# A change to a kernel

A Trainium2 kernel in raw Bass. Each change is traced through the code before it is run; then its result is given, and at the end why.

## The inputs

From the reference program:

~~~python
D_MODEL = 2048
BATCH = 1
SEQ = 256
DEPTH = 1
EPS = 1e-6
CHUNK = 128
A_GROUPS = 8
A_WIDTH = 1024
A_GROUP_DIM = A_WIDTH // A_GROUPS
B_WIDTH = 1024
SHORT_CONV = 3
ATTN_HEADS = 8
ATTN_HEAD_DIM = 128
C_WIDTH = ATTN_HEADS * ATTN_HEAD_DIM
IDX_HEADS = 16
IDX_HEAD_DIM = 64
TOPK_MAX = 256
Q_BLOCK = 128
NUM_BUCKETS = 32
MAX_DISTANCE = 128
NEG_INF = -1e30
SECTION_SIZES = (
    A_WIDTH, A_WIDTH, A_WIDTH,
    B_WIDTH, B_WIDTH, B_WIDTH, B_WIDTH,
    C_WIDTH, C_WIDTH, C_WIDTH, C_WIDTH,
    IDX_HEADS * IDX_HEAD_DIM, IDX_HEAD_DIM, IDX_HEADS,
    D_MODEL, D_MODEL, D_MODEL,
)
IN_COLS = 18512
kernel_name = "hybrid_gated_sgu_shortconv_dsa"
_drawn_inputs = setup_inputs
def setup_inputs(seed: int = 0) -> dict:
    key = jax.random.key(seed)
    ks = jax.random.split(key, 14)
    f32 = jnp.float32
    nrm = lambda k, shape, s: jax.random.normal(k, shape, f32) * s
    return {
        "x": nrm(ks[0], (BATCH, SEQ, D_MODEL), 1.0),
        "norm_g": 1.0 + nrm(ks[1], (DEPTH, D_MODEL), 0.02),
        "w_in": nrm(ks[2], (DEPTH, D_MODEL, IN_COLS), D_MODEL ** -0.5),
        "a_ws": nrm(ks[3], (DEPTH, A_GROUPS, CHUNK, CHUNK), CHUNK ** -0.5),
        "a_b": 1.0 + nrm(ks[4], (DEPTH, A_GROUPS, CHUNK), 0.1),
        "b_conv": nrm(ks[5], (DEPTH, SHORT_CONV, B_WIDTH), SHORT_CONV ** -0.5),
        "p_a": nrm(ks[6], (DEPTH, A_WIDTH, D_MODEL), A_WIDTH ** -0.5),
        "p_b": nrm(ks[7], (DEPTH, B_WIDTH, D_MODEL), B_WIDTH ** -0.5),
        "p_c": nrm(ks[8], (DEPTH, C_WIDTH, D_MODEL), C_WIDTH ** -0.5),
        "w_o": nrm(ks[9], (DEPTH, D_MODEL, D_MODEL), D_MODEL ** -0.5),
        "rel_bias": nrm(ks[10], (NUM_BUCKETS, ATTN_HEADS), 0.5),
        "final_g": 1.0 + nrm(ks[11], (D_MODEL,), 0.02),
    }
def setup_inputs(seed=0):
    import zlib
    import numpy as np
    out = dict(_drawn_inputs(seed))
    spreads = {}
    factors = {'norm_g': 3.01, 'final_g': 8.444, 'a_b': 5.079, 'rel_bias': 4.338}
    for name, (base, spread) in spreads.items():
        noise = np.random.default_rng([zlib.crc32(name.encode()), seed]).standard_normal(out[name].shape)
        drawn = base * np.exp(spread * noise) if base else spread * noise
        out[name] = __import__('jax').numpy.asarray(drawn.astype(out[name].dtype))
    for name, factor in factors.items():
        out[name] = (out[name] * factor).astype(out[name].dtype)
    return out
~~~

## The kernel

This version passes the check below. Parts that the changes do not touch are left out, as marked.

~~~python
from contextlib import ExitStack
import concourse.bass as bass
from concourse import mybir
F32 = mybir.dt.float32
F32R = mybir.dt.float32r
ACT = mybir.ActivationFunctionType
ALU = mybir.AluOpType
AX_X = mybir.AxisListType.X
P = 128
SEQ = 256
D = 2048
T = SEQ // P
KD = D // P
WIDTH = 1024
KW = WIDTH // P
HEADS = 8
IDX_HEADS = 16
IDX_DIM = 64
TOPK = 64
# ... lines 20 to 25 stand in the diff
TAKEN = -3e38
SCALE = float(P) ** -0.5
WARM_UP = 14
PIECES = [(0, 256), (256, 512), (512, 1024), (1024, 1536), (1536, 2048)]
N = 512
RING = 4
KS = 2
# ... lines 33 to 56 left out
CH1, CH2, CH3, CH4, CH5, CH6, CH7, CHP, CHO = 0, 4, 12, 14, 18, 26, 34, 36, 48
Q, K, V, BG, BX, BZ = 0, 2, 4, 6, 8, 10
EARLY = 12
CZ, IQ, BC, AZ, YB, AU, AV, GB, GC, GA = 0, 2, 2, 2, 2, 4, 6, 6, 10, 14
KEEP = 18
# ... lines 62 to 67 stand in the diff
    x_v = x[0].rearrange("(t p) d -> p t d", p=P)
    out_v = out[0].rearrange("(t p) d -> p t d", p=P)
    with ExitStack() as ctx:
        def sb(name, shape, dt=F32):
            return ctx.enter_context(nc.sbuf_tensor(name, shape, dt))
        def sem(name):
            return ctx.enter_context(nc.semaphore(name))
# ... lines 75 to 79 left out
        guard = nc.sbuf_tensor("early", [P, T, EARLY * N], F32)
        early = guard.__enter__()
        guard.__exit__(None, None, None)
        yh = sb("yh", [P, 3 * KW, SEQ], F32R)
        yl = sb("yl", [P, 3 * KW, SEQ], F32R)
        keep = sb("keep", [P, T, KEEP * N])
        ws_t = sb("ws_t", [P, KW, P])
        ident = sb("ident", [P, P])
        flip_s = sb("flip_s", [P, P])
        ik_t = sb("ik_t", [P, SEQ])
        iw = sb("iw", [P, T, IDX_HEADS])
        ab_t = sb("ab_t", [P, KW])
        conv_t = sb("conv_t", [P, TAPS, KW])
        stats = sb("stats", [P, 48])
        psum = ctx.enter_context(nc.psum_tensor("psum", [P, 8, N], F32))
        acc = [psum[:, t] for t in range(T)]
        bank = [psum[:, 2 + i] for i in range(6)]
        acc_p = [[psum[:, T * b + t] for t in range(T)] for b in range(3)]
        bank_m = [psum[:, 6 + i] for i in range(2)]
        def section(buf, slot, n=2):
            return buf[:, :, slot * N:(slot + n) * N]
        def chunk(buf, slot, t):
            return buf[:, t, bass.ds(slot * N, N)]
        def block(buf, slot, i):
# ... lines 104 to 109 stand in the diff
        g_t = early[:, 1, 2 * N:2 * N + KD]
        one = early[:, 1, 3 * N:3 * N + 1]
        one_root = early[:, 1, 3 * N + 1:3 * N + 2]
        ikw_acc = psum[0:IKW, 2, 0:SEQ]
# ... lines 114 to 120 left out
        onehot = early[0:BUCKETS, 0, 2560:2560 + SKEW]
        rel = early[0:BUCKETS, 0, 3072:3072 + HEADS]
        table = early[0:HEADS, 0, 3584:3584 + SKEW]
        iw_n = early[:, 0, 4096:4096 + T * IDX_HEADS]
        iw_s = early[IDX_DIM:IKW, 0, 4608:4608 + SEQ]
        bias = keep[:, 0, 8 * N:12 * N].rearrange("p (h s) -> p h s", h=HEADS)
# ... lines 127 to 143 stand in the diff
        part = section(keep, 1, 1)
        x_o = section(keep, 2, 4)
        fg_all = keep[:, 0, 10 * N:14 * N]
# ... lines 147 to 150 left out
        x_loaded = [sem(f"x_loaded{i}") for i in range(len(PIECES))]
# ... lines 152 to 157 left out
        tile0_done = sem("tile0_done")
        evac = [sem(f"evac{t}") for t in range(T)]
        sq_done, var_done, root_done = sem("sq_done"), sem("var_done"), sem("root_done")
        norm_step = sem("norm_step")
        const_ready, gt_done, gt_ready = sem("const_ready"), sem("gt_done"), sem("gt_ready")
        diag_ready, row_done, ik_ready = sem("diag_ready"), sem("row_done"), sem("ik_ready")
        xt_done, hh_ready, hl_ready = sem("xt_done"), sem("hh_ready"), sem("hl_ready")
        iws_ready, iwt_done, iw_ready = sem("iws_ready"), sem("iwt_done"), sem("iw_ready")
# ... lines 166 to 182 stand in the diff
        xo_ready = [sem(f"xo_ready{t}") for t in range(T)]
        xf_ready, inv_ready, stored = sem("xf_ready"), sem("inv_ready"), sem("stored")
        y_ready = [sem(f"y_ready{n}") for n in ("_vector", "_scalar")]
        half_done, y_stored = sem("half_done"), sem("y_stored")
        rest_ready, last_ready = sem("rest_ready"), sem("last_ready")
        block_ = ctx.enter_context(nc.Block())
        @block_.sync
        def _(sp):
# ... lines 191 to 217 left out
            first = SUB1 + 2 * SUB
            for col, count in PHASE1[1:] + PHASE2 + PHASE3 + PHASE4 + PHASE5 + PHASE6 + PHASE7:
# ... lines 220 to 222 left out
                first += SUB * count
            with sp.Fori(0, 4) as j:
                for b in range(3):
# ... lines 226 to 232 stand in the diff
                for g in range(SUB):
                    load(SUBO + SUB * j + g, (SUB1 + g) % RING, KS * g, w_o_v, N * j)
            sp.wait_ge(merge_ready, 4 * T)
            sp.dma_start(fg_all, final_g.unsqueeze(0).to_broadcast([P, D])).then_inc(fg_loaded, 16)
            for i in range(2):
                half = slice(i * WIDTH, (i + 1) * WIDTH)
                sp.wait_ge(y_ready[i], 2)
                sp.dma_start(out_v[:, 0, half], y_out[:, 0, half]).then_inc(stored, 16)
# ... lines 241 to 246 left out
        def _(pool):
            pool.memset(ident[:], 0.0).then_inc(ident_ready, 1)
            pool.wait_ge(ident_ready, 1)
            pool.affine_select(out=ident[:], in_=ident[:], compare_op=ALU.not_equal, fill=1.0, base=0,
                               pattern=[[-1, P]], channel_multiplier=1).then_inc(ident_ready, 1)
            pool.wait_ge(x_loaded[2], 16)
            pool.dma_start(rel, rel_bias).then_inc(small_loaded, 16)
            pool.dma_start(small[0:KW], a_b[0]).then_inc(small_loaded, 16)
            pool.dma_start(small[KW:KW + TAPS * KW], b_conv[0].rearrange("r (k c) -> (r k) c", c=P)).then_inc(small_loaded, 16)
            pool.dma_start(onehot, buckets).then_inc(small_loaded, 16)
            pool.dma_start(flip_s[:], flip).then_inc(small_loaded, 16)
            pool.dma_start(ws_s.rearrange("p (g s) -> p g s", g=KW), a_ws[0].rearrange("g t s -> t g s")).then_inc(small_loaded, 16)
# ... lines 259 to 281 stand in the diff
                    c = slice(j * N, (j + 1) * N)
                    pool.wait_ge(xo_ready[t], j + 1)
                    pool.tensor_tensor(y_out[:, t, c], x_o[:, t, c], fg_all[:, c], ALU.mult).then_inc(xf_ready, 1)
        @block_.scalar
        def _(act):
            def split(n, slot, turn, width=KS * N):
                act.wait_ge(raw_loaded[slot], 16 * (turn + 1))
# ... lines 289 to 298 left out
            def square(t, i):
                half = slice(i * WIDTH, (i + 1) * WIDTH)
# ... lines 301 to 353 left out
            act.copy(iw[:], bank[5][:, 0:T * IDX_HEADS].rearrange("p (t h) -> p t h", t=T)).then_inc(iw_ready, 1)
            act.wait_ge(table_stored, 16)
            def relus(i):
                act.wait_ge(index_done, i + 1)
                act.wait_ge(score_step, 4 * i + 1)
                for h in range(2):
# ... lines 360 to 372 stand in the diff
                        move(CH2 + c, chunk(early, c, 0))
                    split_ahead(SUB2, c, SUB, g)
            index_chunk(0, False, False)
# ... lines 376 to 385 left out
            with act.Fori(0, 4) as c:
                for g in range(SUB):
                    if g == SUB - 1:
                        move(CH4 + c, chunk(early, BX + c, 0))
                    split_ahead(SUB4, c, SUB, g)
# ... lines 391 to 415 stand in the diff
                        move(CH5 + c, chunk(keep, AZ + c, 0))
                    split_ahead(SUB5, c, SUB, g)
            for c in range(3):
# ... lines 419 to 421 left out
            act.wait_ge(evac[1], CH6)
            act.wait_ge(evac[0], CH6)
            act.activation(section(keep, AZ), section(keep, AZ), ACT.Silu).then_inc(silu_ready, 1)
# ... lines 425 to 435 stand in the diff
            for c in range(3):
                mixing_chunk(c)
            with act.Fori(3, 8) as c:
                mixing_chunk(c)
# ... lines 440 to 456 stand in the diff
            act.wait_ge(evac[0], CHP)
            act.wait_ge(evac[1], CHP)
            def high_merged(j, i):
                act.wait_ge(mt_done, 2 * j + i + 1)
                act.copy(hh[:, bass.ds(4 * j + 2 * i, 2)], bank_m[i].rearrange("p (k t) -> p k t", k=2)).then_inc(mh_ready, 1)
            def outputs(j, first):
                for n in range(3 * SUBP):
                    if n % SUBP == 0:
                        gate = (GC, GA, GB)[n // SUBP]
                        here = keep[:, :, bass.ds((gate + j) * N, N)]
# ... lines 467 to 501 left out
            for i in (2, 3):
                here = y_out[:, 0, i * N:(i + 1) * N]
# ... lines 504 to 514 left out
        def _(dve):
# ... lines 516 to 574 left out
            def scores(i):
                for h in range(2):
                    dve.wait_ge(relu_ready, 2 * i + h + 1)
                    for t, s in enumerate((slice(0, P), slice(P, 384))):
                        if t == 0:
# ... lines 580 to 587 stand in the diff
                        move(0, SUB2 + SUB * c + g, chunk(early, c, 1))
# ... lines 589 to 604 stand in the diff
                    dve.wait_ge(top_step, 2 * n + 1)
                    dve.match_replace(score[:, s], top8[:, t], score[:, s], TAKEN).then_inc(top_step, 1)
# ... lines 607 to 610 left out
            dve.tensor_scalar(mask, score, 0.5 * TAKEN, NEG, ALU.is_gt, ALU.mult).then_inc(mask_ready, 1)
# ... lines 612 to 616 left out
            dve.wait_ge(evac[0], CH5)
            dve.wait_ge(evac[1], CH5)
# ... lines 619 to 625 stand in the diff
                                         bias_m[:, bass.ds(v, 1)].rearrange("p a s -> p (a s)"),
                                         ALU.mult, ALU.add).then_inc(soft_step, 1)
                dve.wait_ge(soft_step, 4 * v + 1)
                dve.reduce_max(tmp2[:, 0:1], logit[:, 0:P], AX_X).then_inc(soft_step, 1)
# ... lines 630 to 714 stand in the diff
                    split_ahead(SUB7, c, SUB, g)
            def low_merged(j, i):
                dve.wait_ge(mh_ready, 2 * j + i + 1)
                here = bass.ds(4 * j + 2 * i, 2)
                dve.tensor_tensor(hl[:, here], bank_m[i].rearrange("p (k t) -> p k t", k=2), hh[:, here].bitcast(F32),
                                  ALU.subtract).then_inc(ml_ready, 1)
            def outputs(j, first):
                for n in range(3 * SUBP):
                    if n in (2, 3) and not first:
                        low_merged(j - 1, n - 2)
                    if n % SUBP == SUBP - 1:
                        b = n // SUBP
                        gate = (GC, GA, GB)[b]
                        dst = merged if b == 0 else part
# ... lines 729 to 743 left out
            def residual(j, t):
                here = x_o[:, t, bass.ds(j * N, N)]
# ... lines 746 to 823 left out
        def _(pe):
# ... lines 825 to 841 left out
            def transpose(dst, src, order=ident):
                return pe.transpose(dst, src, order[:])
# ... lines 844 to 858 left out
            def first_product():
# ... lines 860 to 870 left out
                for j in range(KS):
                    for t in range(T):
                        mm = pe.matmul(acc[t], hl[:, j, t * P:(t + 1) * P], w_h[:, j], start=False, stop=False)
# ... lines 874 to 882 left out
            for k in range(KD):
# ... lines 884 to 889 left out
                mm = pe.matmul(ikw_acc, w_h, hl[:, k], start=False, stop=k == KD - 1)
# ... lines 891 to 898 left out
            for i in range(2):
                for j in range(4):
                    mm = transpose(bank[2 + i][:, j * P:(j + 1) * P], ws_s[:, (4 * i + j) * P:(4 * i + j + 1) * P])
# ... lines 902 to 904 left out
            for t in range(T):
                mm = pe.transpose(bank[5][:, t * IDX_HEADS:(t + 1) * IDX_HEADS], iw_s[:, t * P:(t + 1) * P],
                                  ident[IDX_DIM:IKW, IDX_DIM:IKW])
            mm.then_inc(iwt_done, 1)
            with pe.Fori(1, 4) as c:
                for g in range(SUB):
                    product(SUB1 + SUB * c + g, (SUB1 + g) % RING, g, g == SUB - 1, hh, hl, KS * g, CH1 + c, free=evac)
# ... lines 912 to 938 stand in the diff
                for g in range(SUB):
                    product(SUB3 + SUB * c + g, (SUB1 + g) % RING, g, g == SUB - 1, hh, hl, KS * g, CH3 + c, free=evac)
            with pe.Fori(0, 4) as c:
# ... lines 942 to 987 stand in the diff
                attention_chunk(c)
            def mixing_chunk(c):
                i = first_visit(c)
# ... lines 991 to 1029 stand in the diff
                    for k in range(2):
                        for t in range(T):
                            mm = transpose(bank_m[i][:, (2 * k + t) * P:(2 * k + t + 1) * P],
                                           merged[:, t, (2 * i + k) * P:(2 * i + k + 1) * P])
                    mm.then_inc(mt_done, 1)
# ... lines 1035 to 1062 left out
            for i in range(2):
                cols, dst = slice(i * SEQ, (i + 1) * SEQ), psum[:, i, 0:SEQ]
                for k in range(RING * KS, KD):
                    slot, j = (SUB1 + k // KS) % RING, k % KS
# ... lines 1067 to 1069 left out
                    mm = pe.matmul(dst, hl[:, k, P:], w_h, start=False, stop=k == KD - 1)
                    if i == 1 and k % KS == KS - 1:
                        mm.then_inc(sub_used, 1)
                if i == 0:
# ... lines 1074 to 1082 stand in the diff
    eye = np.eye(P, dtype=np.float32)
    dist = np.maximum(SEQ - 1 - np.arange(SKEW), 0)
    exact = BUCKETS // 2
# ... lines 1086 to 1092 stand in the diff
    from concourse.bass_utils import run_bass_kernel_spmd
    nc = bacc.Bacc("TRN2", target_bir_lowering=False, num_devices=1)
    arrays = {name: np.ascontiguousarray(inputs[name]) for name in _INS}
# ... lines 1096 to 1101 left out
~~~

## The check

Each version is built for the chip and then run in the instruction-level simulator with its race detector on. The run must end, and the outputs must be finite and agree with the reference within bounds. A version can fail by a data race, a semaphore race, a deadlock, NaN or inf, wrong values, a read of memory that it has not written, or a refusal by the build. The simulator fills memory that was never written with NaN and refuses most reads of bytes that still belong to an earlier tile.

## Change 1, to the kernel above

~~~diff
--- before.py
+++ after.py
@@ -20,6 +20,8 @@
 BUCKETS = 32
 MAX_DISTANCE = 128
 TAPS = 3
+TURN = 32
+QUARTERS = P // TURN
 SKEW = 3 * P
 EPS = 1e-6
 NEG = -1e30
@@ -62,6 +64,9 @@
 def trunk(nc, x, norm_g, w_in, a_ws, a_b, b_conv, p_a, p_b, p_c, w_o, rel_bias, final_g,
           flip, buckets, out):
     table_dram = nc.dram_tensor("bias_table", (HEADS, SKEW), F32).ap()
+    iq_away, prob_away = (nc.dram_tensor(f"{n}_away", (P, w), F32).ap() for n, w in (("iq", SEQ), ("prob", 384)))
+    qk_away, cg_away = (nc.dram_tensor(f"{n}_away", (P, 2 * SEQ), F32).ap() for n in ("qk", "cg"))
+    yc_away, ya_away = (nc.dram_tensor(f"{n}_away", (T, P, P), F32).ap().rearrange("t c s -> c t s") for n in ("yc", "ya"))
     rows = lambda w: w.rearrange("(k p) n -> p k n", p=P)
     w_in_v, w_o_v = rows(w_in[0]), rows(w_o[0])
     p_v = [rows(p_c[0]), rows(p_a[0]), rows(p_b[0])]
@@ -104,6 +109,18 @@
             return buf[:, :, bass.ds(slot * N + i * P, P)]
         def blk(ap):
             return ap.rearrange("p (a c) -> p a c", c=P)
+        def blocks(ap):
+            return ap.rearrange("p t (j b) -> p t j b", b=TURN)
+        def turned(ap):
+            return ap.rearrange("p (j b t) -> p t j b", j=QUARTERS, b=TURN)
+        def mirrored(ap):
+            return turned(ap)[:, :, :, ::-1]
+        def by_token(ap):
+            return ap.rearrange("p (c t) -> p t c", c=P)
+        def branch_pair(i):
+            slot, first = ((CZ, 0), (AU, KW), (YB, 2 * KW))[i // 4]
+            k = 2 * (i % 4)
+            return first + k, keep[:, :, slot * N + k * P:slot * N + (k + 2) * P].rearrange("p t (k c) -> p k t c", c=P)
         x_s = section(keep, 4, 4)
         squared = section(keep, 0, 4)
         g_s = early[0:KD, 1, N:N + P]
@@ -127,17 +144,26 @@
         bias_m = keep[:, 0, 12 * N:18 * N].rearrange("p (h s) -> p h s", h=HEADS)
         score = keep[:, 0, 4 * N:4 * N + 384]
         relu = keep[:, 0, 5 * N:5 * N + 768].rearrange("p (h s) -> p h s", h=2)
-        iq_s = keep[:, 1, 4 * N:4 * N + SEQ].rearrange("p (t c) -> p t c", t=T)
-        iq_t = keep[:, 1, 5 * N:5 * N + SEQ]
+        iq_b = keep[:, 1, 4 * N:4 * N + SEQ]
+        iq_x = keep[:, 1, 5 * N:5 * N + SEQ]
+        iq_t = by_token(iq_x)
         mask = keep[:, 1, 6 * N:6 * N + 384]
         top8 = stats[:, 0:16].rearrange("p (b c) -> p b c", b=2)
-        qk_s = keep[:, 1, 12 * N:13 * N].rearrange("p (w t c) -> p w t c", w=2, t=T)
-        qk_t = keep[:, 1, 13 * N:14 * N]
+        qk_b = keep[:, 1, 12 * N:13 * N]
+        qk_x = keep[:, 1, 13 * N:14 * N]
+        qk_t = by_token(qk_x)
         logit = keep[:, 1, 14 * N:14 * N + 384]
         prob = keep[:, 1, 15 * N:15 * N + 384]
-        prob_t = keep[:, 1, 16 * N:16 * N + 384]
+        prob_x = keep[:, 1, 16 * N:16 * N + 384]
+        prob_t = by_token(prob_x)
+        prob_b = keep[:, 1, 17 * N:17 * N + 384]
         nmax, rowsum, rrow = stats[:, 16:18], stats[:, 18:20], stats[:, 20:22]
-        cg_s = early[:, 0, 0:N].rearrange("p (w t c) -> p w t c", w=2, t=T)
+        yc_b = early[:, 0, 10 * N:10 * N + SEQ].rearrange("p (t c) -> p t c", t=T)
+        ya_b = early[:, 0, 10 * N + SEQ:11 * N].rearrange("p (t c) -> p t c", t=T)
+        cg_b = early[:, 0, 11 * N:12 * N]
+        cg_x = early[:, 1, 10 * N:11 * N]
+        cg_t = by_token(cg_x)
+        cx = early[:, 1, 11 * N:11 * N + SEQ]
         conv_y = early[:, 0, N:N + SEQ]
         wsg = early[:, 0, 2 * N:2 * N + P]
         merged = section(keep, 0, 1)
@@ -166,17 +192,21 @@
         small_done, small_ready, ws_masked = sem("small_done"), sem("small_ready"), sem("ws_masked")
         table_done, table_ready, table_stored = sem("table_done"), sem("table_ready"), sem("table_stored")
         bias_loaded, iwn_ready, iwf_done = sem("bias_loaded"), sem("iwn_ready"), sem("iwf_done")
-        iq_ready, iqt_done, iqt_ready = sem("iq_ready"), sem("iqt_done"), sem("iqt_ready")
+        iq_turned, iq_landed = sem("iq_turned"), sem("iq_landed")
         index_done, relu_ready, score_step = sem("index_done"), sem("relu_ready"), sem("score_step")
         score_masked, top_step, mask_ready, bias_masked = sem("score_masked"), sem("top_step"), sem("mask_ready"), sem("bias_masked")
         silu_ready, gate_step = sem("silu_ready"), sem("gate_step")
-        qk_ready, qkt_done, qkt_ready, logit_done = sem("qk_ready"), sem("qkt_done"), sem("qkt_ready"), sem("logit_done")
-        soft_step, prob_ready, probt_done, probt_ready = sem("soft_step"), sem("prob_ready"), sem("probt_done"), sem("probt_ready")
+        qk_turned, qk_landed, logit_done = sem("qk_turned"), sem("qk_landed"), sem("logit_done")
+        soft_step, prob_ready, prob_turned, prob_landed = sem("soft_step"), sem("prob_ready"), sem("prob_turned"), sem("prob_landed")
         pv_done, yc_step = sem("pv_done"), sem("yc_step")
         rrow_ready, norm_prob = sem("rrow_ready"), sem("norm_prob")
-        cg_ready, cgt_done, conv_step = sem("cg_ready"), sem("cgt_done"), sem("conv_step")
+        cg_turned, cg_landed, cx_ready = sem("cg_turned"), sem("cg_landed"), sem("cx_ready")
+        conv_step = sem("conv_step")
+        spilled = sem("spilled")
+        yc_turned, yc_landed = sem("yc_turned"), sem("yc_landed")
+        ya_turned, ya_landed = sem("ya_turned"), sem("ya_landed")
         wsg_ready, mix_done, ya_ready = sem("wsg_ready"), sem("mix_done"), sem("ya_ready")
-        yt_done, yh_ready, yl_ready = sem("yt_done"), sem("yh_ready"), sem("yl_ready")
+        yh_ready, yl_ready = sem("yh_ready"), sem("yl_ready")
         sig_ready, merge_step, merge_ready = sem("sig_ready"), sem("merge_step"), sem("merge_ready")
         mt_done, mh_ready, ml_ready = sem("mt_done"), sem("mh_ready"), sem("ml_ready")
         xo_loaded, fg_loaded, ssq_ready = sem("xo_loaded"), sem("fg_loaded"), sem("ssq_ready")
@@ -226,7 +256,6 @@
                     for g in range(SUBP):
                         n = SUBP * b + g
                         load(SUBP0 + 3 * SUBP * j + n, (SUB1 + n) % RING, KS * g, p_v[b], N * j)
-            sp.wait_ge(yt_done, 8)
             sp.wait_ge(yl_ready, 12)
             sp.dma_start(x_o, x_v).then_inc(xo_loaded, 16)
             with sp.Fori(0, 4) as j:
@@ -259,23 +288,84 @@
             pool.wait_ge(table_ready, 1)
             pool.dma_start(table_dram, table).then_inc(table_stored, 16)
             pool.wait_ge(table_stored, 16)
-            pool.dma_start(bias, bass.AP(table_dram.tensor, 0, [[1, P], [SKEW, HEADS], [1, SEQ]])).then_inc(bias_loaded, 16)
+            for i in range(QUARTERS):
+                pool.dma_start(bias[i * TURN:(i + 1) * TURN],
+                               bass.AP(table_dram.tensor, P - TURN - i * TURN, [[1, TURN], [SKEW, HEADS], [1, SEQ]])).then_inc(bias_loaded, 16)
             pool.wait_ge(small_ready, 4)
             pool.affine_select(out=ws_t[:], in_=ws_t[:], compare_op=ALU.is_ge, fill=0.0, base=0,
                                pattern=[[0, KW], [1, P]], channel_multiplier=-1).then_inc(ws_masked, 1)
+            spills = [0]
+            def exchange(dst, src, away, landed):
+                row = src.shape[1]
+                w = row // QUARTERS
+                pool.dma_start(away, src).then_inc(spilled, 16)
+                spills[0] += 16
+                pool.wait_ge(spilled, spills[0])
+                for j in range(QUARTERS):
+                    pool.dma_start(dst[j * TURN:(j + 1) * TURN].rearrange("a (i c) -> a i c", c=w),
+                                   bass.AP(away.tensor, j * w, [[row, TURN], [TURN * row, QUARTERS], [1, w]])).then_inc(landed, 16)
+            def exchange_block(dst, src, away, landed):
+                for i in range(QUARTERS):
+                    pool.dma_start(bass.AP(away.tensor, i * TURN, [[P, TURN], [TURN * P, T * QUARTERS], [1, TURN]]),
+                                   src[i * TURN:(i + 1) * TURN].rearrange("a t (j b) -> a (t j) b", b=TURN)).then_inc(spilled, 16)
+                spills[0] += 16 * QUARTERS
+                pool.wait_ge(spilled, spills[0])
+                pool.dma_start(dst, away).then_inc(landed, 16)
+            for c in range(KW):
+                pool.wait_ge(iq_turned, c + 1)
+                if c >= 1:
+                    pool.wait_ge(index_done, c)
+                exchange(iq_x, iq_b, iq_away, iq_landed)
             pool.wait_ge(score_step, 1 + 4 * HEADS)
-            for i, c in enumerate((0, SEQ)):
-                pool.affine_select(out=score[:, c:c + P], in_=score[:, c:c + P], compare_op=ALU.is_ge, fill=NEG,
-                                   base=P - 1, pattern=[[-1, P]], channel_multiplier=-1).then_inc(score_masked, 1)
+            pool.wait_ge(ws_masked, 1)
+            def causal(ap, done, count):
+                for i in range(QUARTERS):
+                    here = ap[i * TURN:(i + 1) * TURN]
+                    if count + i >= 1:
+                        pool.wait_ge(done, count + i)
+                    pool.affine_select(out=here, in_=here, compare_op=ALU.is_ge, fill=NEG, base=(i + 1) * TURN - 1,
+                                       pattern=[[-1, P]], channel_multiplier=-1).then_inc(done, 1)
+            for n, c in enumerate((0, SEQ)):
+                causal(score[:, c:c + P], score_masked, QUARTERS * n)
             pool.wait_ge(mask_ready, 1)
             for c in (0, SEQ):
-                pool.affine_select(out=mask[:, c:c + P], in_=mask[:, c:c + P], compare_op=ALU.is_ge, fill=NEG,
-                                   base=P - 1, pattern=[[-1, P]], channel_multiplier=-1).then_inc(bias_masked, 1)
-            pool.wait_ge(bias_masked, 2)
-            pool.wait_ge(bias_loaded, 16)
+                causal(mask[:, c:c + P], bias_masked, QUARTERS * (c // SEQ))
+            pool.wait_ge(bias_masked, 2 * QUARTERS)
+            pool.wait_ge(bias_loaded, 16 * QUARTERS)
             for h in range(HEADS):
                 pool.tensor_tensor(bias_m[:, h, 0:P], bias[:, h, P:SEQ], mask[:, 0:P], ALU.add).then_inc(bias_masked, 1)
                 pool.tensor_tensor(bias_m[:, h, P:], bias[:, h], mask[:, P:], ALU.add).then_inc(bias_masked, 1)
+            def head_exchange(v):
+                pool.wait_ge(qk_turned, 2 * v + 2)
+                if v >= 1:
+                    pool.wait_ge(logit_done, v)
+                exchange(qk_x, qk_b, qk_away, qk_landed)
+            def prob_exchange(v):
+                pool.wait_ge(prob_turned, v + 1)
+                if v >= 1:
+                    pool.wait_ge(pv_done, v)
+                exchange(prob_x, prob_b, prob_away, prob_landed)
+            def yc_exchange(v):
+                pool.wait_ge(yc_turned, v + 1)
+                exchange_block(block(keep, CZ, v), yc_b, yc_away, yc_landed)
+            def gate_exchange(c):
+                pool.wait_ge(cg_turned, 2 * c + 2)
+                if c >= 1:
+                    pool.wait_ge(conv_step, 4 * c)
+                exchange(cg_x, cg_b, cg_away, cg_landed)
+            def ya_exchange(c):
+                pool.wait_ge(ya_turned, c + 1)
+                exchange_block(block(keep, AU, c), ya_b, ya_away, ya_landed)
+            for i in range(HEADS + KW):
+                if i < HEADS:
+                    head_exchange(i)
+                else:
+                    gate_exchange(i - HEADS)
+                    ya_exchange(i - HEADS)
+                if 1 <= i < HEADS + 1:
+                    prob_exchange(i - 1)
+                if 2 <= i < HEADS + 2:
+                    yc_exchange(i - 2)
             pool.wait_ge(fg_loaded, 16)
             for j in range(4):
                 for t in range(T if j < 3 else 1):
@@ -360,13 +450,8 @@
                     act.activation(relu[:, h], bank[1 + h][:, 0:384], ACT.Relu).then_inc(relu_ready, 1)
             def index_chunk(c, before, after):
                 for g in range(SUB):
-                    if g == 0:
-                        act.copy(iq_s, block(keep, IQ, c)).then_inc(iq_ready, 1)
-                    if g == 2:
-                        if before:
-                            relus(c - 1)
-                        act.wait_ge(iqt_done, c + 1)
-                        act.copy(iq_t, bank[0][:, 0:SEQ]).then_inc(iqt_ready, 1)
+                    if g == 2 and before:
+                        relus(c - 1)
                     if g == 6 and after:
                         relus(c)
                     if g == SUB - 1:
@@ -391,25 +476,15 @@
             act.wait_ge(evac[1], CH5)
             act.wait_ge(evac[0], CH5)
             act.activation(section(early, BZ), section(early, BZ), ACT.Silu).then_inc(silu_ready, 1)
-            def heads_in(v):
-                for w, slot in enumerate((Q, K)):
-                    act.copy(qk_s[:, w], block(early, slot, v)).then_inc(qk_ready, 1)
-            def heads_turned(v):
-                act.wait_ge(qkt_done, v + 1)
-                act.copy(qk_t, bank[0]).then_inc(qkt_ready, 1)
             def exponents(v):
                 act.wait_ge(soft_step, 4 * v + 4)
                 if first_visit(v) >= 1:
-                    act.wait_ge(probt_done, v)
+                    act.wait_ge(prob_turned, v)
                 for i, part_ in enumerate((slice(0, P), slice(P, 384))):
                     act.activation(prob[:, part_], logit[:, part_], ACT.Exp, bias=nmax[:, i:i + 1],
                                    accum_out=rowsum[:, i:i + 1]).then_inc(prob_ready, 1)
             def attention_chunk(c):
                 for g in range(SUB):
-                    if g == 0:
-                        heads_in(c)
-                    if g == 2:
-                        heads_turned(c)
                     if g == 4 and first_visit(c) >= 1:
                         exponents(c - 1)
                     if g == SUB - 1:
@@ -425,11 +500,14 @@
             def mixing_chunk(c):
                 for g in range(SUB):
                     if g == 0:
-                        for w, slot in enumerate((BX, BG)):
-                            act.copy(cg_s[:, w], block(early, slot, c)).then_inc(cg_ready, 1)
                         act.copy(wsg, ws_t[:, bass.ds(c, 1)].rearrange("p a t -> p (a t)")).then_inc(wsg_ready, 1)
-                    if g == 4 and first_visit(c) == 0:
-                        exponents(7)
+                    if g == 4:
+                        if first_visit(c) == 0:
+                            exponents(7)
+                        act.wait_ge(cg_landed, 64 * c + 64)
+                        if first_visit(c) >= 1:
+                            act.wait_ge(conv_step, 4 * c)
+                        act.copy(cx.rearrange("p (t c) -> p t c", t=T), cg_t[:, 0:T]).then_inc(cx_ready, 1)
                     if g == SUB - 1:
                         move(CH6 + c, chunk(keep, GC + c, 0))
                     split_ahead(SUB6, c, SUB, g)
@@ -440,17 +518,15 @@
             for c in range(2):
                 for g in range(SUB):
                     n = SUB * c + g
-                    if n % 2:
-                        i = n // 2
-                        act.wait_ge(yt_done, i + 1)
-                        act.copy(yh[:, 2 * i:2 * i + 2], bank[i % 2].rearrange("p (k t) -> p k t", k=2)).then_inc(yh_ready, 1)
-                    if n % 4 == 2:
-                        k = n // 2 - 1
-                        if k == 0:
+                    if 2 <= n < 14:
+                        k, y = branch_pair(n - 2)
+                        if n == 2:
+                            act.wait_ge(yc_landed, 16 * KW)
+                        if n == 6:
+                            act.wait_ge(ya_landed, 16 * KW)
+                        if n == 10:
                             act.wait_ge(conv_step, 4 * KW)
-                        act.copy(yh[:, 2 * KW + k:2 * KW + k + 2].rearrange("p k (t c) -> p k t c", t=T),
-                                 keep[:, :, YB * N + k * P:YB * N + (k + 2) * P].rearrange("p t (k c) -> p k t c", c=P)
-                                 ).then_inc(yh_ready, 1)
+                        act.copy(yh[:, k:k + 2].rearrange("p k (t c) -> p k t c", t=T), y).then_inc(yh_ready, 1)
                     if g == SUB - 1:
                         move(CH7 + c, chunk(keep, GB + c, 0))
                     split_ahead(SUB7, c, SUB, g)
@@ -580,8 +656,13 @@
                             dve.wait_ge(score_step, 4 * i + 2 * h + 1)
                         dve.scalar_tensor_tensor(score[:, s], relu[:, h, s], iw[:, t, bass.ds(2 * i + h, 1)],
                                                  score[:, s], ALU.mult, ALU.add).then_inc(score_step, 1)
+            dve.wait_ge(evac[0], CH2)
             def index_chunk(c, before, after):
                 for g in range(SUB):
+                    if g == 0:
+                        if before:
+                            dve.wait_ge(iq_landed, 64 * c)
+                        dve.transpose(mirrored(iq_b), blocks(block(keep, IQ, c))).then_inc(iq_turned, 1)
                     if g == 4 and before:
                         scores(c - 1)
                     if g == SUB - 1:
@@ -589,16 +670,14 @@
                     split_ahead(SUB2, c, SUB, g)
                     if g == SUB - 1 and after:
                         scores(c)
-            index_chunk(0, False, False)
-            with dve.Fori(1, 7) as c:
-                index_chunk(c, True, False)
-            index_chunk(7, True, True)
+            for c in range(KW):
+                index_chunk(c, c >= 1, c == KW - 1)
             for c in range(2):
                 for g in range(SUB):
                     n = SUB * c + g
                     t, s = n % 2, (slice(0, P), slice(P, 384))[n % 2]
                     if n == 0:
-                        dve.wait_ge(score_masked, 2)
+                        dve.wait_ge(score_masked, 2 * QUARTERS)
                     if n >= 2:
                         dve.wait_ge(top_step, 2 * (n - 1))
                     dve.max(top8[:, t], score[:, s]).then_inc(top_step, 1)
@@ -619,7 +698,7 @@
             dve.tensor_tensor(section(early, BX), section(early, BX), section(keep, BC), ALU.mult).then_inc(gate_step, 1)
             dve.wait_ge(silu_ready, 2)
             dve.tensor_tensor(section(early, BG), section(early, BG), section(early, BZ), ALU.mult).then_inc(gate_step, 1)
-            dve.wait_ge(bias_masked, 2 + 2 * HEADS)
+            dve.wait_ge(bias_masked, 2 * QUARTERS + 2 * HEADS)
             def logits_masked(v):
                 dve.wait_ge(logit_done, v + 1)
                 dve.scalar_tensor_tensor(logit, bank[1][:, 0:384], SCALE,
@@ -630,85 +709,91 @@
                 dve.reduce_max(tmp2[:, 1:2], logit[:, P:], AX_X).then_inc(soft_step, 1)
                 dve.wait_ge(soft_step, 4 * v + 3)
                 dve.tensor_scalar(nmax, tmp2, -1.0, None, ALU.mult).then_inc(soft_step, 1)
-            def normalised(v):
+            def turn_heads(v, i):
+                if i >= 1:
+                    dve.wait_ge(qk_landed, 64 * v)
+                for w, slot in enumerate((Q, K)):
+                    dve.transpose((turned if w else mirrored)(qk_b)[:, T * w:T * w + T], blocks(block(early, slot, v))).then_inc(qk_turned, 1)
+            def normalised(v, i):
                 dve.wait_ge(prob_ready, 2 * v + 2)
                 dve.reciprocal(rrow, rowsum).then_inc(rrow_ready, 1)
                 dve.wait_ge(rrow_ready, v + 1)
                 for t, s in enumerate((slice(0, P), slice(P, 384))):
                     dve.tensor_scalar(prob[:, s], prob[:, s], rrow[:, t:t + 1], None, ALU.mult).then_inc(norm_prob, 1)
-            def probs_turned(v):
-                dve.wait_ge(probt_done, v + 1)
-                dve.tensor_copy(prob_t, bank[2][:, 0:384]).then_inc(probt_ready, 1)
-            def gated(v):
+                dve.wait_ge(norm_prob, 2 * v + 2)
+                if i >= 1:
+                    dve.wait_ge(prob_landed, 64 * v)
+                dve.transpose(mirrored(prob_b), blocks(blk(prob))).then_inc(prob_turned, 1)
+            def gated(v, i):
                 dve.wait_ge(pv_done, v + 1)
                 here = block(keep, CZ, v)
                 dve.tensor_tensor(here, bank[3][:, 0:SEQ].rearrange("p (t s) -> p t s", t=T), here,
                                   ALU.mult).then_inc(yc_step, 1)
+                dve.wait_ge(yc_step, v + 1)
+                if i >= 1:
+                    dve.wait_ge(yc_landed, 16 * v)
+                dve.transpose(yc_b, here).then_inc(yc_turned, 1)
             def attention_step(g, v, i):
-                if g == 2 and 2 <= i < 10:
-                    probs_turned(v - 2)
+                if g == 0 and i < 8:
+                    turn_heads(v, i)
                 if g == 3 and 1 <= i < 9:
                     logits_masked(v - 1)
                 if g == 5 and 1 <= i < 9:
-                    normalised(v - 1)
-                if g == 6 and 3 <= i < 11:
-                    gated(v - 3)
+                    normalised(v - 1, i - 1)
+                if g == 6 and 2 <= i < 10:
+                    gated(v - 2, i - 2)
             def attention_chunk(c):
                 for g in range(SUB):
                     attention_step(g, c, first_visit(c))
                     if g == SUB - 1:
                         move(0, SUB5 + SUB * c + g, chunk(keep, AZ + c, 1))
                     split_ahead(SUB5, c, SUB, g)
-            for c in range(3):
-                attention_chunk(c)
-            with dve.Fori(3, 8) as c:
+            for c in range(HEADS):
                 attention_chunk(c)
             dve.wait_ge(silu_ready, 3)
             dve.tensor_tensor(section(keep, AU), section(keep, AU), section(keep, AZ), ALU.mult).then_inc(gate_step, 1)
             dve.wait_ge(gate_step, 3)
             def mixing_chunk(c):
                 for g in range(SUB):
-                    if first_visit(c) < 3:
-                        attention_step(g, 8 + c, 8 + c)
+                    if g == 0:
+                        for w, slot in enumerate((BX, BG)):
+                            dve.transpose(turned(cg_b)[:, T * w:T * w + T], blocks(block(early, slot, c))).then_inc(cg_turned, 1)
                     if g == 3:
-                        dve.wait_ge(cgt_done, c + 1)
-                        tap = [conv_t[:, r, bass.ds(c, 1)] for r in range(TAPS)]
-                        dve.tensor_scalar(conv_y, bank[0][:, 0:SEQ], tap[2], None, ALU.mult).then_inc(conv_step, 1)
-                        for r in range(1, TAPS):
-                            dve.wait_ge(conv_step, 4 * c + r)
-                            dve.scalar_tensor_tensor(conv_y[:, r:], bank[0][:, 0:SEQ - r], tap[2 - r], conv_y[:, r:],
-                                                     ALU.mult, ALU.add).then_inc(conv_step, 1)
-                        dve.wait_ge(conv_step, 4 * c + 3)
-                        dve.tensor_tensor(block(keep, YB, c), conv_y.rearrange("p (t s) -> p t s", t=T),
-                                          bank[0][:, SEQ:].rearrange("p (t s) -> p t s", t=T), ALU.mult).then_inc(conv_step, 1)
-                    if g == 5:
                         dve.wait_ge(mix_done, c + 1)
                         dve.scalar_tensor_tensor(block(keep, AU, c), bank[4][:, 0:SEQ].rearrange("p (t s) -> p t s", t=T),
                                                  ab_t[:, bass.ds(c, 1)], block(keep, AU, c), ALU.add,
                                                  ALU.mult).then_inc(ya_ready, 1)
+                        dve.wait_ge(ya_ready, c + 1)
+                        if first_visit(c) >= 1:
+                            dve.wait_ge(ya_landed, 16 * c)
+                        dve.transpose(ya_b, block(keep, AU, c)).then_inc(ya_turned, 1)
+                    if first_visit(c) < 2:
+                        attention_step(g, 8 + c, 8 + c)
+                    if g == 6:
+                        dve.wait_ge(cx_ready, c + 1)
+                        tap = [conv_t[:, r, bass.ds(c, 1)] for r in range(TAPS)]
+                        dve.tensor_scalar(conv_y, cx, tap[2], None, ALU.mult).then_inc(conv_step, 1)
+                        for r in range(1, TAPS):
+                            dve.wait_ge(conv_step, 4 * c + r)
+                            dve.scalar_tensor_tensor(conv_y[:, r:], cx[:, 0:SEQ - r], tap[2 - r], conv_y[:, r:],
+                                                     ALU.mult, ALU.add).then_inc(conv_step, 1)
+                        dve.wait_ge(conv_step, 4 * c + 3)
+                        dve.tensor_tensor(block(keep, YB, c), conv_y.rearrange("p (t s) -> p t s", t=T),
+                                          cg_t[:, T:], ALU.mult).then_inc(conv_step, 1)
                     if g == SUB - 1:
                         move(0, SUB6 + SUB * c + g, chunk(keep, GC + c, 1))
                     split_ahead(SUB6, c, SUB, g)
-            for c in range(3):
-                mixing_chunk(c)
-            with dve.Fori(3, 8) as c:
+            for c in range(KW):
                 mixing_chunk(c)
             dve.wait_ge(conv_step, 4 * KW)
             for c in range(2):
                 for g in range(SUB):
                     n = SUB * c + g
-                    done = (n + 1) // 2 + (n + 2) // 4
-                    if n % 2:
-                        i = n // 2
-                        dve.wait_ge(yh_ready, done)
-                        dve.tensor_tensor(yl[:, 2 * i:2 * i + 2], bank[i % 2].rearrange("p (k t) -> p k t", k=2),
-                                          yh[:, 2 * i:2 * i + 2].bitcast(F32), ALU.subtract).then_inc(yl_ready, 1)
-                    if n % 4 == 2:
-                        k = n // 2 - 1
-                        dve.wait_ge(yh_ready, done)
-                        dve.tensor_tensor(yl[:, 2 * KW + k:2 * KW + k + 2].rearrange("p k (t c) -> p k t c", t=T),
-                                          keep[:, :, YB * N + k * P:YB * N + (k + 2) * P].rearrange("p t (k c) -> p k t c", c=P),
-                                          yh[:, 2 * KW + k:2 * KW + k + 2].bitcast(F32).rearrange("p k (t c) -> p k t c", t=T),
+                    if 2 <= n < 14:
+                        k, y = branch_pair(n - 2)
+                        dve.wait_ge(yh_ready, n - 1)
+                        dve.tensor_tensor(yl[:, k:k + 2].rearrange("p k (t c) -> p k t c", t=T), y,
+                                          yh[:, k:k + 2].bitcast(F32).rearrange("p k (t c) -> p k t c", t=T),
                                           ALU.subtract).then_inc(yl_ready, 1)
                     if g == SUB - 1:
                         move(0, SUB7 + n, chunk(keep, GB + c, 1))
@@ -912,27 +997,26 @@
             pe.wait_ge(iwn_ready, T)
             pe.matmul(bank[5][:, 0:T * IDX_HEADS], flip_s[:], iw_n, start=True, stop=True).then_inc(iwf_done, 1)
             pe.wait_ge(ik_ready, 3)
-            def index(i):
-                pe.wait_ge(iqt_ready, i + 1)
+            def index(i, first=False):
+                pe.wait_ge(iq_landed, 64 * i + 64)
+                if not first:
+                    pe.wait_ge(relu_ready, 2 * i)
                 for h in range(2):
                     half = slice(h * IDX_DIM, (h + 1) * IDX_DIM)
-                    pe.matmul(bank[1 + h][:, 0:P], iq_t[half, 0:P], ik_t[half, 0:P], start=True, stop=True)
-                    mm = pe.matmul(bank[1 + h][:, P:384], iq_t[half, P:SEQ], ik_t[half], start=True, stop=True)
+                    q = [iq_t[half, t] for t in range(T)]
+                    pe.matmul(bank[1 + h][:, 0:P], q[0], ik_t[half, 0:P], start=True, stop=True)
+                    mm = pe.matmul(bank[1 + h][:, P:384], q[1], ik_t[half], start=True, stop=True)
                 mm.then_inc(index_done, 1)
-            def index_chunk(c, before, after):
+            def index_chunk(c, before, after, first=False):
                 for g in range(SUB):
                     product(SUB2 + SUB * c + g, (SUB1 + g) % RING, g, g == SUB - 1, hh, hl, KS * g, CH2 + c, free=evac)
-                    if g == 1:
-                        if before:
-                            index(c - 1)
-                        pe.wait_ge(iq_ready, c + 1)
-                        for t in range(T):
-                            mm = transpose(bank[0][:, t * P:(t + 1) * P], iq_s[:, t], flip_s)
-                        mm.then_inc(iqt_done, 1)
+                    if g == 1 and before:
+                        index(c - 1, first)
                     if g == 5 and after:
                         index(c)
             index_chunk(0, False, False)
-            with pe.Fori(1, 7) as c:
+            index_chunk(1, True, False, first=True)
+            with pe.Fori(2, 7) as c:
                 index_chunk(c, True, False)
             index_chunk(7, True, True)
             for c in range(2):
@@ -942,46 +1026,31 @@
                 for g in range(SUB):
                     product(SUB4 + SUB * c + g, (SUB1 + g) % RING, g, g == SUB - 1, hh, hl, KS * g, CH4 + c, free=evac)
             def values(v, i):
-                pe.wait_ge(probt_ready, v + 1)
+                pe.wait_ge(prob_landed, 64 * v + 64)
                 if i >= 1:
                     pe.wait_ge(yc_step, v)
                 vs = [early[:, t, bass.ds(V * N + v * P, P)] for t in range(T)]
-                pe.matmul(bank[3][:, 0:P], prob_t[:, 0:P], vs[0], start=True, stop=True)
-                pe.matmul(bank[3][:, P:SEQ], prob_t[:, P:SEQ], vs[0], start=True, stop=False)
-                pe.matmul(bank[3][:, P:SEQ], prob_t[:, SEQ:384], vs[1], start=False, stop=True).then_inc(pv_done, 1)
+                p = [prob_t[:, i] for i in range(3)]
+                pe.matmul(bank[3][:, 0:P], p[0], vs[0], start=True, stop=True)
+                pe.matmul(bank[3][:, P:SEQ], p[1], vs[0], start=True, stop=False)
+                pe.matmul(bank[3][:, P:SEQ], p[2], vs[1], start=False, stop=True).then_inc(pv_done, 1)
             def logits(v, i):
-                pe.wait_ge(qkt_ready, v + 1)
+                pe.wait_ge(qk_landed, 64 * v + 64)
                 if i >= 1:
                     pe.wait_ge(soft_step, 4 * v - 3)
-                pe.matmul(bank[1][:, 0:P], qk_t[:, 0:P], qk_t[:, SEQ:SEQ + P], start=True, stop=True)
-                pe.matmul(bank[1][:, P:384], qk_t[:, P:SEQ], qk_t[:, SEQ:], start=True, stop=True).then_inc(logit_done, 1)
-            def turn_probs(v):
-                pe.wait_ge(norm_prob, 2 * v + 2)
-                for i in range(3):
-                    mm = transpose(bank[2][:, i * P:(i + 1) * P], prob[:, i * P:(i + 1) * P], flip_s)
-                mm.then_inc(probt_done, 1)
-            def turn_heads(v):
-                pe.wait_ge(qk_ready, 2 * v + 2)
-                for w in range(2):
-                    for t in range(T):
-                        mm = transpose(bank[0][:, (2 * w + t) * P:(2 * w + t + 1) * P], qk_s[:, w, t], ident if w else flip_s)
-                mm.then_inc(qkt_done, 1)
-            def attention_natives(v, i):
-                if 3 <= i < 11:
-                    values(v - 3, i - 3)
+                q = [qk_t[:, t] for t in range(T)]
+                pe.matmul(bank[1][:, 0:P], q[0], qk_t[:, T], start=True, stop=True)
+                pe.matmul(bank[1][:, P:384], q[1], qk_t[:, T:], start=True, stop=True).then_inc(logit_done, 1)
+            def attention(v, i):
+                if 2 <= i < 10:
+                    values(v - 2, i - 2)
                 if 1 <= i < 9:
                     logits(v - 1, i - 1)
-            def attention_turns(v, i):
-                if 2 <= i < 10:
-                    turn_probs(v - 2)
-                if i < 8:
-                    turn_heads(v)
             def attention_chunk(c):
                 for g in range(SUB):
                     product(SUB5 + SUB * c + g, (SUB1 + g) % RING, g, g == SUB - 1, hh, hl, KS * g, CH5 + c, free=evac)
                     if g == 1:
-                        attention_natives(c, first_visit(c))
-                        attention_turns(c, first_visit(c))
+                        attention(c, first_visit(c))
             for c in range(3):
                 attention_chunk(c)
             with pe.Fori(3, 8) as c:
@@ -991,39 +1060,20 @@
                 for g in range(SUB):
                     product(SUB6 + SUB * c + g, (SUB1 + g) % RING, g, g == SUB - 1, hh, hl, KS * g, CH6 + c, free=evac)
                     if g == 1:
-                        if i < 3:
-                            attention_natives(8 + c, 8 + c)
+                        if i < 2:
+                            attention(8 + c, 8 + c)
                         pe.wait_ge(wsg_ready, c + 1)
                         if i >= 1:
                             pe.wait_ge(ya_ready, c)
-                            pe.wait_ge(conv_step, 4 * c)
                         pe.matmul(bank[4][:, 0:SEQ], wsg, block(keep, AV, c), start=True, stop=True).then_inc(mix_done, 1)
-                        if i < 3:
-                            attention_turns(8 + c, 8 + c)
-                        pe.wait_ge(cg_ready, 2 * c + 2)
-                        for w in range(2):
-                            for t in range(T):
-                                mm = transpose(bank[0][:, (2 * w + t) * P:(2 * w + t + 1) * P], cg_s[:, w, t])
-                        mm.then_inc(cgt_done, 1)
             for c in range(3):
                 mixing_chunk(c)
             with pe.Fori(3, 8) as c:
                 mixing_chunk(c)
-            pe.wait_ge(ya_ready, KW)
             for c in range(2):
                 for g in range(SUB):
                     n = SUB * c + g
                     product(SUB7 + n, (SUB1 + g) % RING, g, g == SUB - 1, hh, hl, KS * g, CH7 + c, free=evac)
-                    if n % 2 == 0:
-                        i = n // 2
-                        slot, k = (CZ, AU)[i // 4], 2 * (i % 4)
-                        if i >= 2:
-                            pe.wait_ge(yl_ready, yl_after(i - 2))
-                        for j in range(2):
-                            for t in range(T):
-                                mm = transpose(bank[i % 2][:, (2 * j + t) * P:(2 * j + t + 1) * P],
-                                               keep[:, t, slot * N + (k + j) * P:slot * N + (k + j + 1) * P])
-                        mm.then_inc(yt_done, 1)
             def transpose_merged(j):
                 pe.wait_ge(merge_ready, T * j + T)
                 for i in range(2):
@@ -1074,9 +1124,6 @@
                     mm.then_inc(half_done, 1)
 def first_visit(c):
     return c if isinstance(c, int) else 3
-def yl_after(i):
-    n = 2 * i + 1
-    return (n + 1) // 2 + (n + 2) // 4
 _INS = ['x', 'norm_g', 'w_in', 'a_ws', 'a_b', 'b_conv', 'p_a', 'p_b', 'p_c', 'w_o', 'rel_bias', 'final_g']
 def _constants():
     import numpy as np
@@ -1086,7 +1133,8 @@
     large = exact + (np.log(np.maximum(dist, 1) / exact) / np.log(MAX_DISTANCE / exact) * (BUCKETS - exact)).astype(np.int64)
     bucket = np.where(dist < exact, dist, np.minimum(large, BUCKETS - 1))
     onehot = (np.arange(BUCKETS)[:, None] == bucket[None]).astype(np.float32)
-    return {"flip": np.ascontiguousarray(eye[::-1]), "buckets": onehot}
+    flip = eye.reshape(QUARTERS, TURN, P)[:, ::-1].reshape(P, P)
+    return {"flip": np.ascontiguousarray(flip), "buckets": onehot}
 def kernel(**inputs):
     import numpy as np
     import concourse.bacc as bacc
~~~

### Trace

1. Hunks in order.
 - Constants: `TURN = 32`, `QUARTERS = 4`. Six DRAM scratch tensors (`iq`, `prob`, `qk`, `cg`, `yc`, `ya`).
 - View helpers `blocks`, `turned`, `mirrored`, `by_token`, `branch_pair`.
 - Buffers: `iq_b/iq_x` in `keep` t=1 slots 4, 5; `qk_b/qk_x` in 12, 13; `prob_x` in 16; `prob_b` in 17; `yc_b/ya_b` in `early` t=0 slot 10; `cg_b` in t=0 slot 11; `cg_x`, `cx` in t=1 slots 10, 11.
 - Semaphores: `*_turned`, `*_landed`, `spilled`, `cx_ready` replace the PE turn semaphores. `sync` drops its `yt_done` wait.
 - GpSimd: bias load in four parts, the exchanges, masks per quarter.
 - ScalarE: copies removed, `cx` copy added, `yh` split reordered.
 - VectorE: block transposes, loops unrolled, convolution reads `cx`, `yl` reordered.
 - TensorE: transposes removed, strided operands, new waits. `flip` is reversed per quarter.

2. Does the two-part transpose give the right matrix? `dve.transpose(mirrored(iq_b), blocks(...))` works on 32×32 blocks, which the Trainium skill's VectorE page gives as that transpose's reach. Ignoring the mirror, `iq_b[32i+a, j, b, t] = in[32i+b, t, 32j+a]`. `exchange` has row 256 and w 64: partition `32j+a`, segment i comes from `j*64 + a*256 + i*32*256`. So `iq_x[32j+a, (i b t)] = in[32i+b, t, 32j+a]`, and `by_token` reads it with token `32i+b`. For qk and cg, w = 128 with four t; for prob, w = 96 with three. All close.

3. Is the mirror consistent? Queries sit reversed within each quarter. Row `32i+a` is token `32i+31-a`, so the bias offset should be `127-(32i+31-a) = 96-32i+a`; the code has `P - TURN - i * TURN` plus a. The mask base `(i+1)*TURN-1` with multiplier -1 gives the same token. `flip_s` is block-reversed and symmetric, so `iw` matches. `mirrored(prob_b)` restores token order. Keys and the gate inputs use `turned`, unreversed. Consistent.

4. `exchange_block`: DRAM offset `32i + 128a + 4096(tj) + b` is `[t, c=32j+a, s=32i+b]`, whose source is `yc_b[32i+a, t, 32j+b] = in[32i+b, t, 32j+a]`. The `(t j)` merge is regular, since t steps 128 and j steps 32 four times. The load back through `t c s -> c t s` fills the block by channel. `branch_pair` reads `(k c)` with c as the token, as `yh` expects.

5. Index stage, by hand. Chunk 0: DVE waits `evac[0] >= 4`, then raises `iq_turned` to 1; GpSimd spills and waits 16, and four loads raise `iq_landed` to 64. Chunk 1: DVE waits 64 before rewriting `iq_b`; PE `index(0, first)` waits 64. GpSimd waits `iq_turned >= 2` and `index_done >= 1`. Middle c=4: DVE and `index(3)` wait 256, and PE waits `relu_ready >= 6`, which protects banks 1 and 2 from ScalarE's reads. Last: `index(7)` waits 512 and `relu_ready >= 14`, supplied by `relus(6)` at g=2. No cycle.

6. Could partial DMA increments satisfy a wait early? The DMA page warns of that when two DMAs share a semaphore. Here each wait takes the sum of everything issued: 64 per exchange, and the next exchange is held by `index_done`, `logit_done`, `pv_done` or `conv_step`. `spilled` is drained to its full total each time; a block spill adds 64 and waits for it.

7. Does DVE read IQ after its own and ScalarE's moves? t=0 closes by `evac[0] >= CH2`. For t=1, block 0 lies in slot 2, moved in chunk 2. The unprinted lines of `move` and `product` are not fully visible, but `free=evac` and a move of chunk 3 between them suggest the order. Later, ScalarE overwrites IQ slot 2 in phase 3: it has already passed `index_done >= 8`, which follows `iq_landed` and `iq_turned`. Closed.

8. Attention, chunk i=4. DVE g0 waits `qk_landed >= 256`, then writes `qk_b`. PE g1: `values(2)` waits `prob_landed >= 192`, `logits(3)` waits `qk_landed >= 256`, `soft_step >= 9`. GpSimd finished head 3, prob 2, yc 1 in its iteration 3. DVE g3 masks logits 3, g5 turns prob 3 after `prob_landed >= 192`, g6 gates head 2 after `pv_done >= 3` and turns it after `yc_landed >= 32`. GpSimd iteration 4 takes head 4, prob 3, yc 2 in the order they appear. No wait looks forward.

9. The hand-over is the likeliest place for a cycle. GpSimd iteration 8 runs `gate_exchange(0)` (turned at DVE g0), `ya_exchange(0)` (g3 after `mix_done`), `prob_exchange(7)` (g5), `yc_exchange(6)` (g6). PE's `attention(8)` needs prob 6 and head 7, both from iteration 7. ScalarE g4 needs `exponents(7)` and `cg_landed >= 64`. DVE g6 does `gated(6)` before it waits `cx_ready`. Iteration 9 repeats this with gate 1, ya 1, yc 7, and `values(7)` waits 512 from iteration 8. Iteration 15 ends with ya 7. No cycle.

10. Reuse of `cg_b` has no `cg_landed` wait on DVE. Chunk c-1 waited `cx_ready >= c`, which ScalarE raises after `cg_landed >= 64c`, so both the spill and the DRAM reads are over. `cx` and `cg_x` are held by `conv_step >= 4c`. The other scratch tensors are held by DVE's landed waits before the next turn.

11. Overlaps. `wsg` covers K head 0, read by DVE at `turn_heads(0)`; ScalarE's softmax waits come after it through `logit_done` and `soft_step`. Slots 12 to 17 at t=1 are rewritten by moves in mixing chunks 2 to 7, after `logit_done >= 8` and `pv_done >= 8`. BZ is consumed before `yc_b` and `cg_x` are written there. `exponents` waits `prob_turned >= v` before overwriting `prob`.

12. Counts and removed waits. `bias_masked` is 8 + 16 = 24 as DVE waits; `bias_loaded` 64; `score_masked` 8. `yh` and `yl` each fire for n = 2..13, 12 times, so `yl_ready >= 12` still guards `x_o`. ScalarE waits `yc_landed` and `ya_landed` at 128 before reading, and DVE follows through `yh_ready`. PE no longer reads CZ or AU, so `yt_done` has no reader left to protect.

13. Operands. The transposes take at most three free dimensions, are SBUF to SBUF and multiples of 32 in both sizes; GpSimd touches no PSUM. Quarter slices start at 0, 32, 64, 96. PE operands step 2, 3 or 4 elements along the partition, and `qk_t[:, T:]` has 256 columns in one bank. The negative step of `[::-1]` and a 4-byte block transpose are the points on which the Trainium skill does not say; nothing printed contradicts them.

14. No step ended in a fault. The riskiest access is the reuse of `cg_b` with its DRAM copy, closed by `dve.wait_ge(cx_ready, c + 1)`. Residual risk is a builder rule on the transpose's operands or an unprinted alias. The forecast is a pass.

Verdict before the run: it passes the check (chance of passing: 72 in 100).

### Result

The version passed the check. It also gave the right result on a Trainium2 chip.

## Why change 1 passed

A near version failed with a data race:

~~~text
RaceCondition: Single-core race (core 0)
WRITE(yh) without proper synchronization with prior op READ(early) that updates spilled to 1488, but this WRITE only waited on spilled >= 1472. The prior op is SDMA packets on SWDGE queue 0 (qPoolDynamic) engines 0,1,2,3,4,5,6,7,8,9,10,11,12,13,14,15 (#246 on engine 0).
Prior Instruction I-1536 :  PL DMACopy wait:S[ya_turned]>=8 out=[dt.float32@ya_away_set:[[128, 32], [4096, 8], [1, 32]]] in=[dt.float32@early_set+5376:[[12288, 32], [32, 8], [1, 32]]] queue=qPoolDynamic mode=Copy oob_is_err=True cce_op=AluOpType.bypass single_packet=False ant_dge_precooked=False  update:S[spilled]+=16
[cut]
~~~

From that version to this one:

~~~diff
--- before.py
+++ after.py
@@ -119,5 +119,5 @@
             return ap.rearrange("p (c t) -> p t c", c=P)
         def branch_pair(i):
-            slot, first = ((CZ, 0), (YB, 2 * KW), (AU, KW))[i // 4]
+            slot, first = ((CZ, 0), (AU, KW), (YB, 2 * KW))[i // 4]
             k = 2 * (i % 4)
             return first + k, keep[:, :, slot * N + k * P:slot * N + (k + 2) * P].rearrange("p t (k c) -> p k t c", c=P)
@@ -524,7 +524,7 @@
                             act.wait_ge(yc_landed, 16 * KW)
                         if n == 6:
+                            act.wait_ge(ya_landed, 16 * KW)
+                        if n == 10:
                             act.wait_ge(conv_step, 4 * KW)
-                        if n == 10:
-                            act.wait_ge(ya_landed, 16 * KW)
                         act.copy(yh[:, k:k + 2].rearrange("p k (t c) -> p k t c", t=T), y).then_inc(yh_ready, 1)
                     if g == SUB - 1:
~~~

`yh` takes bytes freed by `early`: `guard.__exit__` runs just before `yh = sb(...)`. `yh` holds 24·256 = 6144 floats per partition, the size of `early[:, 0]` (12·512). `ya_b` starts at 10·512 + 256 = 5376, the `early_set+5376` of the message, so it is `yh` row 21.

In the near version the YB group came second. By `branch_pair`, n = 8 wrote rows 20 and 21 with no wait for `ya_landed`; ScalarE had waited for `yc_landed` at n = 2 and `conv_step` at n = 6. The message does not name the row written. The last `ya_b` spill could still be reading. Spills total 4·8·16 + 2·8·64 = 1536, so 1472 is everything before the last block exchange and 1488 its first quarter's DMA, as the message says.

Here `act.wait_ge(ya_landed, 16 * KW)` stands at n = 6. Rows 20 and 21 are written at n = 12. `ya_landed` = 128 needs the eighth load, issued only after `pool.wait_ge(spilled, spills[0])` reached 1536, so every spill read is over.

The deciding rule is the DMA page's: of a DMA's completion count, only the full value means that all its data has landed. The aliasing comes from the code and the message. `conv_step` covers the spills only up to 1472, through `cx_ready` and `cg_landed`; it says nothing of the last `ya_b` spill.

The trace in hindsight. Step 12 carried the line that matters, the `ya_landed` wait at 128, but justified it only by ScalarE's reading of AU. Step 11 listed overlaps and left out `yh` and `yl` over `early`, the place where the near version broke; step 14 named `cg_b` as the riskiest access instead. Step 7 rested on the unprinted `move` and `product`. The result settles step 13's doubts on the negative step and the 4-byte block transpose: the build accepts them, and the chip run gave the right result.

To carry over. When DMA staging buffers are put into a region whose bytes a later tensor reuses, check that the first write of each overlapping row follows a full-count wait that covers the last DMA read there, especially when the order of those writes changes.
